# A change to a kernel

A Trainium2 kernel in Tile. Each change is traced through the code before it is run; then its result is given, and at the end why.

## The inputs

From the reference program:

~~~python
D_MODEL = 1024
BATCH = 1
SEQ = 128
DEPTH = 2
DEC_BATCH = 1
DEC_SEQ = 1024
PAST_LEN = 128
GRID_W = 64
N_MIXERS = 2
N_LRU_LAYERS = (DEPTH + 1) // 2
N_SG_LAYERS = DEPTH // 2
LRU_WIDTH = (4 * D_MODEL // 3) // 128 * 128
LRU_HEADS = LRU_WIDTH // 128
LRU_BLOCK = LRU_WIDTH // LRU_HEADS
LRU_C = 8.0
CONV_W = 4
CHUNK = 128
SG_WIDTH = 2 * D_MODEL
SG_GROUPS = 8
SG_GROUP_DIM = SG_WIDTH // SG_GROUPS
N_EXPERTS = 16
EC_FACTOR = 2
EXPERT_FF = D_MODEL
RMS_EPS = 1e-6
POS_BASE = 10000.0
kernel_name = 'hybrid_rglru_sgmlp_ec_diffusion_step'
~~~

The reference program's inputs, by name, type and shape:

~~~text
x_prompt: float32 [1, 128, 1024]
x_sample: float32 [1, 1024, 1024]
state_lru: float32 [1, 1, 2, 1280]
c: float32 [1, 1024]
c_ctx: float32 [1024]
norm1_g: float32 [2, 1024]
norm2_g: float32 [2, 1024]
w_mod: float32 [2, 1024, 6144]
b_mod: float32 [2, 6144]
lru_w_in: float32 [1, 1024, 2560]
lru_conv_w: float32 [1, 4, 1280]
lru_conv_b: float32 [1, 1280]
lru_w_a: float32 [1, 2, 10, 128, 128]
lru_b_a: float32 [1, 2, 1280]
lru_w_x: float32 [1, 2, 10, 128, 128]
lru_b_x: float32 [1, 2, 1280]
lru_lam: float32 [1, 2, 1280]
lru_w_out: float32 [1, 1280, 1024]
sg_w_in: float32 [1, 1024, 4096]
sg_norm_g: float32 [1, 2048]
sg_w_s: float32 [1, 8, 128, 128]
sg_b_s: float32 [1, 8, 128]
sg_w_out: float32 [1, 2048, 1024]
moe_router: float32 [2, 1024, 16]
moe_w_gate: float32 [2, 16, 1024, 1024]
moe_w_up: float32 [2, 16, 1024, 1024]
moe_w_down: float32 [2, 16, 1024, 1024]
final_norm_g: float32 [1024]
~~~

## The kernel

This version passes the check below. Parts that the changes do not touch are left out, as marked.

~~~python
import math
from contextlib import ExitStack
import concourse.bass as bass
import concourse.tile as tile
from concourse import mybir
from concourse._compat import with_exitstack
F32 = mybir.dt.float32
F32R = mybir.dt.float32r
BF = mybir.dt.bfloat16
I32 = mybir.dt.int32
AF = mybir.ActivationFunctionType
OP = mybir.AluOpType
AX = mybir.AxisListType
PSUM = bass.MemoryType.PSUM
DRAM = bass.MemoryType.DRAM
D = 1024
NS = 1024
NP = 128
P = 128
KD = D // P
DEPTH = 2
LW = 1280
NH = LW // P
SGW = 2048
SGG = 8
NE = 16
# ... lines 27 to 29 left out
NCH = 9
W = 1158
WP = W // 3
PCOL = 1027
# ... lines 34 to 44 left out
):
    nc = tc.nc
    V, A, PE, G, SP = nc.vector, nc.scalar, nc.tensor, nc.gpsimd, nc.sync
    def pool_of(es, name, bufs=1, space=None):
        kw = {} if space is None else {"space": space}
        return es.enter_context(tc.tile_pool(name=name, bufs=bufs, reuse_waits="tile", **kw))
    cp = ctx.enter_context(tc.tile_pool(name="cp", bufs=1))
    sm = ctx.enter_context(tc.tile_pool(name="sm", bufs=2))
    dp = ctx.enter_context(tc.tile_pool(name="dp", bufs=1, space=DRAM))
# ... lines 54 to 60 stand in the diff
    mt_d = dp.tile([NCH, P, NK * P], F32, name="mt_d")
    y_d = dp.tile([NS + NP, 512], F32, name="y_d")
    cond = cp.tile([P, KD, 2], F32, name="cond")
    A.dma_start(cond[:, :, 0], c_ctx.rearrange("(p k) -> p k", k=KD))
    A.dma_start(cond[:, :, 1], c.rearrange("o (p k) -> (o p) k", k=KD))
    ident = cp.tile([P, P], F32, name="ident")
    A.dma_start(ident, k_ident)
    sc = cp.tile([P, KD, 32], F32, name="sc")
    V.memset(sc, 0.0)
    A.activation(sc[:, :, 0:2], cond, AF.Silu)
    before = cp.tile([P, P], BF, name="before")
    slot1 = cp.tile([P, P], BF, name="slot1")
    ones = cp.tile([P, P], BF, name="ones")
    V.memset(ones, 1.0)
# ... lines 75 to 80 stand in the diff
        s = sm.tile([P, NCH], F32, tag="rs_s", name="rss" + name)[:, :width]
        A.activation(s, v, AF.Sqrt)
        return v, s
    def rstd_end(out, v, s, width, name):
        r = sm.tile([P, NCH], F32, tag="rs_r", name="rsr" + name)[:, :width]
        V.reciprocal(r, s)
        t = sm.tile([P, NCH], F32, tag="rs_t", name="rst" + name)[:, :width]
        V.tensor_mul(t, r, r)
        V.tensor_mul(t, t, v)
        V.tensor_scalar(t, t, -0.5, 1.5, op0=OP.mult, op1=OP.add)
        V.tensor_mul(out, r, t)
    def split(raw, hi, lo):
        A.copy(hi, raw)
        V.tensor_sub(lo, raw, hi)
# ... lines 95 to 103 stand in the diff
            self.ps = None
        def load(self, k):
            wt = self.wt[k] = self.wpool.tile([P, self.width], F32, tag="wm", name=f"wm{self.id}_{k}",
# ... lines 107 to 169 stand in the diff
        return 1 if ch < 8 else 0
# ... lines 171 to 181 stand in the diff
            self.xnp = carry.tile([P, D], F32, tag="xnp", name=f"xnp{l}")
# ... lines 183 to 189 stand in the diff
            for n in range(2):
                cs = slice(512 * n, 512 * (n + 1))
                V.tensor_mul(t[:, cs], yps[n], self.g1[m][:, cs])
            V.tensor_add(xt, xt, t)
            G.dma_start(x_d[rows(ch), :], xt)
            ss = sm.tile([P, 1], F32, tag="ss", name=f"pss{l}_{ch}")
            A.activation(t, xt, AF.Square, accum_out=ss)
            r = sm.tile([P, 1], F32, tag="rstd", name=f"prstd{l}_{ch}")
            rstd_end(r, *rstd_var(ss, D, 1, f"p{l}_{ch}"), 1, f"p{l}_{ch}")
            xn = self.xn[ch] = self.xnp if ch == 8 else t
            V.tensor_scalar_mul(xn, xt, r)
            if ch < 8:
                G.dma_start(xn_d[rows(ch), :], xn)
        def turn(self, ch):
            l, m, xn = self.l, conds(ch), self.xn.pop(ch)
            s, sh = NORM[l, 2]
            hT = self.hT[ch] = self.pool.tile([P, KD, P], F32, tag="hT", name=f"hT{l}_{ch}")
# ... lines 207 to 213 stand in the diff
        def logits(self, ch):
            l, hT = self.l, self.hT.pop(ch)
            pl = self.ps.tile([P, P], F32, tag="misc", name=f"pl{l}_{ch}", bufs=1)
            for h in range(2):
                for q in range(4):
                    PE.matmul(pl[32 * q:32 * q + 32, :], self.rt[:, 4 * h + q, :], hT[:, 4 * h + q, :],
# ... lines 220 to 222 left out
            pz = self.ps.tile([P, NE], F32, tag="misc", name=f"pz{l}_{ch}", bufs=1)
# ... lines 224 to 242 left out
        V.tensor_reduce(mx, e, axis=AX.X, op=OP.add)
        V.reciprocal(mx, mx)
        V.tensor_tensor(af[:, n0:n1], e, mx[:, :, None].to_broadcast([P, n, NE]), op=OP.mult)
    class Route:
        def __init__(self, l, lg, keep, pool, pspool):
            self.l, self.lg, self.ps = l, lg, pspool
            self.af = keep.tile([P, NCH, NE], F32, name=f"af{l}")
            self.posm = keep.tile([P, 8, NE], F32, name=f"posm{l}")
            self.info = keep.tile([P, 8, NE, 5], BF, name=f"info{l}")
            def small(name, shape, dt=F32):
                return pool.tile(shape, dt, tag="rt_" + name, name=f"{name}{l}", bufs=1)
            self.ex = small("ex", [P, 8, NE])
            self.cands = [small(f"cand{i}", [P, 4, NE]) for i in range(2)]
            self.mask = small("mask", [P, 3, 8, NE], BF)
            self.ge = small("ge", [P, 2, 8, NE], BF)
            self.run = small("run", [P, 9, 2, NE], BF)
            self.need = small("need", [P, NE])
            self.t0 = small("t0", [P, 8, NE])
            self.t1 = small("t1", [P, 8, NE])
# ... lines 262 to 273 left out
                ps = self.ps.tile([P, 3, NE], F32, tag="misc", name=f"cnt{self.l}_{r}", bufs=1)
# ... lines 275 to 279 left out
        def finish(self):
# ... lines 281 to 287 left out
            pp = self.ps.tile([P, 2, 8, NE], F32, tag="tr", name=f"pre{l}")
            PE.matmul(pp, before, ge, start=True, stop=False)
            PE.matmul(pp, ones, run[:, 0:8].rearrange("p c t e -> p t c e"), start=False, stop=True)
            pc = self.ps.tile([P, NE], F32, tag="misc", name=f"cgt{l}", bufs=1)
# ... lines 292 to 304 left out
            V.tensor_copy(info[:, :, :, 3], t0)
            V.tensor_tensor(t0, t0, info[:, :, :, 3], op=OP.subtract)
            V.tensor_copy(info[:, :, :, 4], t0)
# ... lines 308 to 315 stand in the diff
        eh = ExitStack()
# ... lines 317 to 327 stand in the diff
            SP.dma_start(t, win[:, :, kind * LW + P * h:kind * LW + P * (h + 1)])
            raw[kind, h] = t
        def split_w(kind, h):
            r = raw.pop((kind, h))
            wh = wp.tile([P, KD, P], F32R, tag="whi", name=f"wh{kind}_{h}", bufs=2)
            wl = wp.tile([P, KD, P], F32R, tag="wlo", name=f"wl{kind}_{h}", bufs=2)
            split(r, wh, wl)
            ready[kind, h] = wh, wl
        def load_g(h):
            g = graw[h] = wp.tile([P, 4, P], F32, tag="graw", name=f"gr{h}", bufs=1)
            for d in range(2):
                SP.dma_start(g[:, 2 * d], lru_w_a[0, d, h])
                SP.dma_start(g[:, 2 * d + 1], lru_w_x[0, d, h])
        def split_g(h):
            gh = wp.tile([P, 4, P], F32R, tag="ghi", name=f"gh{h}", bufs=1)
            gl = wp.tile([P, 4, P], F32R, tag="glo", name=f"gl{h}", bufs=1)
            split(graw.pop(h), gh, gl)
            return gh, gl
# ... lines 346 to 424 stand in the diff
        lam = par[:, 90:110]
        q = [pp.tile([P, 20], F32, name=f"sp_{i}") for i in range(4)]
        A.activation(q[0], lam, AF.Abs)
        A.activation(q[0], q[0], AF.Exp, scale=-1.0)
# ... lines 429 to 436 left out
        V.tensor_mul(q[2], q[2], q[0])
        V.tensor_scalar(q[3], lam, -1.0, 0.0, op0=OP.mult, op1=OP.max)
        V.tensor_add(q[2], q[2], q[3])
# ... lines 440 to 462 stand in the diff
            wh, wl = ready.pop((kind, h))
            ps = h3(f"pj{kind}_{h}")
            def one(i, k):
                cs = slice(WP * i, WP * (i + 1))
                PE.matmul(ps[:, i, 0:WP], wh[:, k], hi[:, k, cs], start=(k == 0), stop=False)
                PE.matmul(ps[:, i, 0:WP], wh[:, k], lo[:, k, cs], start=False, stop=False)
                PE.matmul(ps[:, i, 0:WP], wl[:, k], hi[:, k, cs], start=False, stop=(k == KD - 1))
# ... lines 470 to 482 left out
        def tmp(tag, name, bufs=1, dt=F32):
            return tp.tile([P, W], dt, tag=tag, name=name, bufs=bufs)
        def conv(h, ps):
# ... lines 486 to 494 left out
            xh = tmp("xh", f"xh{h}", dt=F32R)
            xl = tmp("xl", f"xl{h}", dt=F32R)
            split(xc, xh, xl)
            return xc, xh, xl
        def ri(h, d, j, xh, xl, gh, gl):
            ps = h3(f"ri{h}_{d}_{j}")
            for i in range(3):
                cs = slice(WP * i, WP * (i + 1))
                o = ps[:, i, 0:WP]
                PE.matmul(o, gh[:, 2 * d + j], xh[:, cs], start=True, stop=False)
                PE.matmul(o, gh[:, 2 * d + j], xl[:, cs], start=False, stop=False)
                PE.matmul(o, gl[:, 2 * d + j], xh[:, cs], start=False, stop=True)
# ... lines 507 to 513 stand in the diff
                V.tensor_tensor_scan(*ops, init, op0=OP.mult, op1=OP.add)
            G.tensor_copy(fin[:, n:n + 1], hv[:, NS + NP - 1:NS + NP] if d == 0 else hv[:, NS:NS + 1])
        def gate_out(h, hv, gt):
            V.tensor_add(hv[0][:, 0:NS + NP], hv[0][:, 0:NS + NP], hv[1][:, 0:NS + NP])
            V.tensor_mul(hv[0][:, 0:NS], hv[0][:, 0:NS], gt[:, 0:NS])
            V.tensor_mul(hv[0][:, NS:NS + NP], hv[0][:, NS:NS + NP], gt[:, PCOL:PCOL + NP])
            G.dma_start(hg_d[h], hv[0][:, 0:NS + NP])
# ... lines 521 to 534 stand in the diff
        xb = conv(0, ps)
        gg = split_g(0)
        load_w(0, 1)
        load_g(1)
        last = None
        for h in range(NH):
            more = h + 1 < NH
            xc, xh, xl = xb
# ... lines 543 to 547 left out
            gt = tmp("gt", f"gt{h}", 2)
# ... lines 549 to 551 left out
            ti, tr, tau, pr_, pi_ = {}, {}, {}, {}, {}
# ... lines 553 to 599 left out
            hv = [tmp("ae", f"hv{h}_0", 2)]
            scan(h, 0, hv[0], tau[0], ti[0])
            V.scalar_tensor_tensor(ae[1], ae[1], 1.0, sq[1], op0=OP.add, op1=OP.mult)
            V.tensor_mul(ti[1], ti[1], ae[1])
            def last(h=h, hv=hv, a=tau[1], u=ti[1], gt=gt):
                hv.append(tmp("ae", f"hv{h}_1", 2))
                scan(h, 1, hv[1], a, u)
# ... lines 607 to 622 stand in the diff
        eo = ExitStack()
        op_ = pool_of(eo, "l0o", 2)
        ps3 = pool_of(eo, "l0ps3", 2, PSUM)
        who = op_.tile([P, NH, D], F32R, name="who", bufs=1)
        wlo = op_.tile([P, NH, D], F32R, name="wlo", bufs=1)
# ... lines 628 to 632 left out
        def load_wo(h):
            wor[h] = op_.tile([P, D], F32, tag="wor", name=f"wor{h}", bufs=3)
            SP.dma_start(wor[h], lru_w_out[0, rows(h)])
        def split_hg(ch):
            hh = op_.tile([P, NH, P], F32R, tag="hgh", name=f"hgh{ch}")
            hl = op_.tile([P, NH, P], F32R, tag="hgo", name=f"hgo{ch}")
            split(hgs.pop(ch), hh, hl)
            return hh, hl
# ... lines 641 to 649 stand in the diff
        def mod_load():
# ... lines 651 to 672 stand in the diff
            PE.matmul(yps[:, n], hh[:, h], who[:, h, cs], start=(h == 0), stop=False)
            PE.matmul(yps[:, n], hh[:, h], wlo[:, h, cs], start=False, stop=False)
            PE.matmul(yps[:, n], hl[:, h], who[:, h, cs], start=False, stop=(h == NH - 1))
        def y_of(ch):
            return ps3.tile([P, 2, 512], F32, tag="y", name=f"y0_{ch}")
        for ch in range(8):
# ... lines 679 to 691 left out
            else:
# ... lines 693 to 700 left out
                if ch + 2 < NCH:
                    load_hg(ch + 2)
                post.fetch(ch)
                for h in range(5, NH):
                    ymm(ch, hh, hl, yps, 1, h)
# ... lines 706 to 718 stand in the diff
        work = [lambda n=n, h=h: ymm(8, hh, hl, yps, n, h) for n in range(2) for h in range(NH)]
        for f in work[:7]:
            f()
        post.turn(7)
        for f in work[7:11]:
            f()
        post.logits(7)
        route = Route(0, post.lg, carry, op_, ps3)
# ... lines 727 to 747 stand in the diff
    def sgu_mixer(carry_of):
        NT = NS + NP
        es = ExitStack()
        kp = pool_of(es, "l1k")
        wsh = kp.tile([P, SGG, P], F32R, name="wsh")
        wsl = kp.tile([P, SGG, P], F32R, name="wsl")
        bs = kp.tile([P, SGG], F32, name="bs")
        vss = kp.tile([P, NCH, 4], F32, name="vss")
        vr = kp.tile([P, NCH], F32, name="vr")
        eh = ExitStack()
        hp = pool_of(eh, "l1h")
        hi = hp.tile([P, KD, NT], F32R, name="h1_hi")
        lo = hp.tile([P, KD, NT], F32R, name="h1_lo")
# ... lines 761 to 767 stand in the diff
            for q in range(2):
                r = raw[i, q] = wp.tile([P, 4, 512], F32, tag="wr", name=f"sgr{i}_{q}", bufs=2)
                SP.dma_start(r, win[:, 4 * q:4 * q + 4, 512 * blocks[i]:512 * (blocks[i] + 1)])
        def split_w(i, q):
            th = wp.tile([P, 4, 512], F32R, tag="wh", name=f"sgh{i}_{q}", bufs=4)
            tl = wp.tile([P, 4, 512], F32R, tag="wl", name=f"sgl{i}_{q}", bufs=4)
            split(raw.pop((i, q)), th, tl)
# ... lines 775 to 783 left out
            ps = ps1.tile([P, 4, P], F32, tag="tr", name=f"wsT{h}")
# ... lines 785 to 788 left out
        ps = ps1.tile([P, SGG], F32, tag="tr", name="bsT")
# ... lines 790 to 793 left out
        def fetch(ch):
            xs[ch] = tp.tile([P, D], F32, tag="xt", name=f"x1_{ch}", bufs=4)
            SP.dma_start(xs[ch], x_d[rows(ch), :])
        def norm(ch):
            xt = xs[ch]
            ss = sm.tile([P, 1], F32, tag="ss", name=f"ss1_{ch}")
            j = tp.tile([P, D], F32, tag="hnt", name=f"sq1_{ch}", bufs=2)
            A.activation(j, xt, AF.Square, accum_out=ss)
            r = sm.tile([P, 1], F32, tag="rstd", name=f"rstd1_{ch}")
            rstd_end(r, *rstd_var(ss, D, 1, f"1_{ch}"), 1, f"1_{ch}")
            V.tensor_scalar_mul(xt, xt, r)
        def turn(ch):
            xt, m = xs.pop(ch), conds(ch)
            tmp = tp.tile([P, KD, P], F32, tag="hnt", name=f"hnt1_{ch}", bufs=2)
# ... lines 808 to 814 stand in the diff
            split(tmp, hi[:, :, rows(ch)], lo[:, :, rows(ch)])
        def uv(i, ch):
            b, cs = blocks[i], rows(ch)
            ps = ps1.tile([P, 512], F32, tag="uv", name=f"uv{b}_{ch}", bufs=4)
            for k in range(KD):
                th, tl = ready[i, k // 4]
                PE.matmul(ps, hi[:, k, cs], th[:, k % 4], start=(k == 0), stop=False)
# ... lines 822 to 829 left out
        for ch in (8, 0, 1, 2):
# ... lines 831 to 840 left out
        for ch in range(8):
# ... lines 842 to 849 left out
        for i in range(1, 8):
# ... lines 851 to 857 left out
            if i == 4:
                ss = sm.tile([P, NCH], F32, tag="vss", name="vsum")
# ... lines 860 to 862 left out
        carry = carry_of(1)
        eo = ExitStack()
        op_ = pool_of(eo, "l1o", 2)
        ps3 = pool_of(eo, "l1ps3", 2, PSUM)
# ... lines 867 to 887 left out
        def prep_v(ch, half):
            v = vs[ch]
            for q in (half,):
                cs = slice(D * q, D * (q + 1))
# ... lines 892 to 896 left out
        def sv(ch, g):
            u, (vh, vl) = us[ch], vhl[ch, g // 4]
            cu = slice(256 * g, 256 * (g + 1))
            cs = slice(256 * (g % 4), 256 * (g % 4 + 1))
# ... lines 901 to 910 left out
        def back(ch, q):
            mt, mh, ml = prod[ch]
            pt = ps3.tile([P, 4, P], F32, tag="tr", name=f"mt{ch}_{q}")
# ... lines 914 to 961 left out
            back(0, q)
        for ch in range(NCH):
            first(ch)
# ... lines 965 to 971 stand in the diff
            SP.dma_start(mt, mt_d[ch])
        def load_y(ch):
            t = ye[ch] = op_.tile([P, 512], F32, tag="ye", name=f"yf{ch}")
            SP.dma_start(t, y_d[rows(ch), :])
        def split_m(ch):
            mh = op_.tile([P, NK, P], F32R, tag="mh", name=f"mhb{ch}")
            ml = op_.tile([P, NK, P], F32R, tag="ml", name=f"mlb{ch}")
# ... lines 979 to 989 left out
        for ch in range(8):
# ... lines 991 to 1016 left out
        post.turn(7)
        for f in work[9:13]:
            f()
        post.logits(7)
# ... lines 1021 to 1041 stand in the diff
    def moe(l, post, route, carry):
        es = ExitStack()
        lg, xnp, af, posm, info = post.lg, post.xnp, route.af, route.posm, route.info
        rp = pool_of(es, f"moer{l}")
# ... lines 1046 to 1052 stand in the diff
        gs = rp.tile([P, NE], F32, name=f"gs{l}")
        raws, ws, xg, evac = {}, {}, {}, {}
        S, H, sg, oT = {}, {}, {}, {}
        NPAIR = 12 * NE
        def load(i, parts=1):
            if i >= 3 * NE:
                return
# ... lines 1060 to 1066 stand in the diff
            for q in range(parts):
                SP.dma_start(t[:, :, n * q:n * (q + 1)], src[:, :, n * q:n * (q + 1)])
        def block(n, b):
            i, j = divmod(n, 4)
            return raws[i][:, :, P * (2 * j + b):P * (2 * j + b + 1)]
        def split_hi(n, b):
            if n < NPAIR:
                hi = wp.tile([P, KD, P], F32R, tag="whi", name=f"whi{l}_{n}_{b}", bufs=7)
                A.copy(hi, block(n, b))
                ws[n, b] = [hi]
        def split_lo(n, b):
            if n < NPAIR:
                lo = wp.tile([P, KD, P], F32R, tag="wlo", name=f"wlo{l}_{n}_{b}", bufs=6)
# ... lines 1080 to 1089 left out
        def slots_b(e, ohs):
# ... lines 1091 to 1093 left out
            s = sm.tile([P, 5], F32, tag="sls", name=f"sls{l}_{e}")
            V.tensor_copy(s, ps[:, 0:5])
            V.scalar_tensor_tensor(idxs[:, e:e + 1], s[:, 1:2], 128.0, s[:, 0:1], op0=OP.mult, op1=OP.add)
            V.tensor_reduce(gs[:, e:e + 1], s[:, 2:5], axis=AX.X, op=OP.add)
            xg[e] = tp.tile([P, D], F32, tag="xg", name=f"xg{l}_{e}")
            G.indirect_dma_start(out=xg[e], out_offset=None, in_=xn_d[:, :],
                                 in_offset=bass.IndirectOffsetOnAxis(ap=idxs[:, e:e + 1], axis=0))
# ... lines 1101 to 1107 stand in the diff
            V.tensor_copy(tmp[:, :, P:], pt[:, :, CAPP * e:CAPP * (e + 1)])
            for k in range(KD):
                A.activation(tmp[:, k, 0:P], ps[:, k], AF.Identity, bias=sh2[:, 1, k:k + 1], scale=s2[:, 1, k:k + 1])
            return tmp
        def tokens_c(e, tmp):
# ... lines 1113 to 1121 left out
        gt = rq.tile([P, NE, P], BF, name=f"gt{l}")
# ... lines 1123 to 1132 left out
        pr = psw.tile([P, 512], F32, tag="sl", name=f"rank{l}")
# ... lines 1134 to 1137 left out
        V.tensor_scalar_add(rk, pr[:, 0:NE], 1.0)
        oh = rq.tile([P, NE, CAPP], F32R, name=f"ohp{l}")
        V.tensor_tensor(oh, rk[:, :, None].to_broadcast([P, NE, CAPP]),
                        slot1[:, None, 0:CAPP].to_broadcast([P, NE, CAPP]), op=OP.is_equal)
        og = rq.tile([P, NE, CAPP], F32, name=f"og{l}")
# ... lines 1143 to 1149 stand in the diff
            PE.matmul(ps, xh[:, k], ohf, start=True, stop=False)
            PE.matmul(ps, xl[:, k], ohf, start=False, stop=True)
            A.activation(pt[:, k], ps, AF.Identity, bias=sh2[:, 0, k:k + 1], scale=s2[:, 0, k:k + 1])
        for h in range(2):
            ps = psw.tile([P, 512], F32, tag="sl", name=f"ogT{l}_{h}")[:, 0:P]
            PE.transpose(ps, og[:, 8 * h:8 * h + 8].rearrange("p e s -> p (e s)"), ident)
# ... lines 1156 to 1186 left out
                    sg[e] = tp.tile([P, KD, 144], F32, tag="tmp", name=f"sg{l}_{e}")
# ... lines 1188 to 1195 left out
                    oT[e] = carry.tile([P, KD, P], F32, tag="xnp", name=f"oT{l}_{e}")
# ... lines 1197 to 1200 left out
            ps = psw.tile([P, KD, P], F32, tag="tr", name=f"oTT{l}_{e}")
# ... lines 1202 to 1211 left out
            ps = psw.tile([P, KD, P], F32, tag="tr", name=f"pdT{l}_{h}")
# ... lines 1213 to 1218 left out
            ps = psw.tile([P, 2, 512], F32, tag="tr", name=f"yp{l}_{h}")
# ... lines 1220 to 1225 left out
        hold = {}
        for n in range(NPAIR):
            e, i = divmod(n, 12)
            rest = evacuate(n - 1) if n > 0 else None
            matmuls(n, range(6))
            split_lo(n + 2, 0)
# ... lines 1232 to 1237 stand in the diff
            more = e + 1 < NE
            if i == 0 and e > 0:
                hold["o"] = out_a(e - 1)
            if i == 1:
                if e > 0:
                    out_b(e - 1, hold.pop("o"))
                if more:
                    hold["s"] = slots_a(e + 1)
            if i == 2 and more:
                slots_b(e + 1, hold.pop("s"))
            if e == 8 and i == 4:
# ... lines 1249 to 1256 stand in the diff
                tokens_c(e + 1, hold.pop("t"))
        evacuate(NPAIR - 1)
        ps = out_a(NE - 1)
# ... lines 1260 to 1262 left out
    def finish():
        with ExitStack() as es:
# ... lines 1265 to 1268 left out
            xs, st = {}, {}
            def fetch(ch):
                xs[ch] = pool.tile([P, D], F32, tag="xt", name=f"fx{ch}", bufs=5)
# ... lines 1272 to 1274 left out
            for i in range(NCH + 1):
                if i < NCH:
                    ch = order[i]
                    ss = sm.tile([P, 1], F32, tag="ss", name=f"fss{ch}")
# ... lines 1279 to 1284 left out
                    r = sm.tile([P, 1], F32, tag="rstd", name=f"frstd{ch}")
# ... lines 1286 to 1290 left out
    for l, mixer in enumerate((lru_mixer, sgu_mixer)):
        ec = ExitStack()
        pools = {}
        def carry_of(l):
            pools[l] = ec.enter_context(tc.tile_pool(name=f"carry{l}", bufs=1, reuse_waits="tile", side="right"))
            return pools[l]
        post, route = mixer(carry_of)
# ... lines 1298 to 1305 left out
def _constants():
# ... lines 1307 to 1311 left out
    row = np.arange(16, dtype=f)[:, None] * freq
    col = np.arange(64, dtype=f)[:, None] * freq
    row = np.concatenate([np.sin(row), np.cos(row)], axis=1).astype(f)
    col = np.concatenate([np.sin(col), np.cos(col)], axis=1).astype(f)
# ... lines 1316 to 1327 left out
def kernel(**inputs):
# ... lines 1329 to 1336 left out
    for name in _INS + list(consts):
        a = _np.ascontiguousarray(inputs[name] if name in inputs else consts[name])
        arrays[f"in_{name}_dram"] = a
        args.append(nc.dram_tensor(f"in_{name}_dram", a.shape, _mybir.dt.from_np(a.dtype), kind="ExternalInput").ap())
    for i, (shape, dtype) in enumerate(_OUTS):
        dt = _mybir.dt.from_np(_np.dtype(dtype))
        args.append(nc.dram_tensor(f"out_{i}_dram", shape, dt, kind="ExternalOutput").ap())
# ... lines 1344 to 1347 left out
~~~

## The check

Each version is built for the chip and then run in the instruction-level simulator with its race detector on. The run must end, and the outputs must be finite and agree with the reference within bounds. A version can fail by a data race, a semaphore race, a deadlock, NaN or inf, wrong values, a read of memory that it has not written, or a refusal by the build. The simulator fills memory that was never written with NaN and refuses most reads of bytes that still belong to an earlier tile. Tile gives a tile its slot at its first write; tiles of one tag take their slots in the order in which the code first writes them, while other ready work may be reordered; a deadlock over slots is found when the kernel is built.

## Change 1, to the kernel above

~~~diff
--- before.py
+++ after.py
@@ -54,7 +54,7 @@
     ctx.enter_context(tc.manual_schedule())
     x_d = dp.tile([NS + NP, D], F32, name="x_d")
     xn_d = dp.tile([NS, D], F32, name="xn_d")
-    mod_d = dp.tile([DEPTH, 2, 6 * D], F32, name="mod_d")
+    mod_d = dp.tile([DEPTH, 2, D], F32, name="mod_d")
     hg_d = dp.tile([NH, P, NS + NP], F32, name="hg_d")
     uv_d = dp.tile([NS + NP, 2 * SGW], F32, name="uv_d")
     NK = SGW // P
@@ -75,6 +75,8 @@
     sel = cp.tile([P, NE], F32, name="sel")
     bits = cp.tile([P, 15, 3], I32, name="bits")
     tok_c = cp.tile([P, 8, 2], BF, name="tok_c")
+    NG, ST = 110, 142
+    par = cp.tile([P, 162], F32, name="par")
     def rstd_var(ss, n, width, name):
         v = sm.tile([P, NCH], F32, tag="rs_v", name="rsv" + name)[:, :width]
         V.tensor_scalar(v, ss, 1.0 / n, EPS, op0=OP.mult, op1=OP.add)
@@ -95,9 +97,9 @@
     NORM = {}
     modc = {}
     class Mod:
-        def __init__(self, l, c0, n, wpool, bufs, width=2048):
-            self.width = width
+        def __init__(self, l, c0, n, wpool, bufs, psum, width=2048):
             self.l, self.c0, self.n, self.wpool, self.bufs = l, c0, n, wpool, bufs
+            self.psum, self.width = psum, width
             self.id = f"{l}_{c0 // D}"
             self.src = w_mod[l].rearrange("(p k) n -> p k n", k=KD)
             self.wt = {}
@@ -107,63 +109,68 @@
                                               bufs=self.bufs)[:, :self.n]
             SP.dma_start(wt, self.src[:, k, self.c0:self.c0 + self.n])
         def mul(self, k, groups=None):
+            if self.ps is None:
+                self.ps = self.psum(f"mod{self.id}")
+                self.b = sm.tile([P, 512], F32, tag="modb", name=f"modb{self.id}", bufs=1)
+                G.memset(self.b, 0.0)
+                for t in range(self.n // 512):
+                    c = self.c0 + 512 * t
+                    SP.dma_start(self.b[32 * t:32 * t + 2, :], b_mod[self.l:self.l + 1, c:c + 512].broadcast_to([2, 512]))
             wt = self.wt[k]
             for t in range(self.n // 512) if groups is None else groups:
                 PE.matmul(self.ps[32 * t:32 * t + 32, :], sc[:, k, :], wt[:, 512 * t:512 * (t + 1)],
                           start=(k == 0), stop=(k == KD - 1))
-        def store(self):
-            l, n = self.l, self.n // 16
-            ev = sm.tile([P, 512], F32, tag="modev", name=f"modev{self.id}", bufs=1)
-            A.copy(ev[:n], self.ps[:n])
+        def end(self):
+            n = self.n // 16
+            self.ev = self.b
+            V.tensor_add(self.ev[:n], self.ps[:n], self.b[:n])
             for t in range(self.n // 512):
                 c = self.c0 + 512 * t
-                G.dma_start(mod_d[l, :, c:c + 512], ev[32 * t:32 * t + 2, :])
-            self.todo = []
-            for a in range(self.c0 // D, (self.c0 + self.n) // D):
-                if a in (2, 5):
+                if c // D == 2:
+                    SP.dma_start(mod_d[self.l, :, c - 2 * D:c - 2 * D + 512], self.ev[32 * t:32 * t + 2, :])
+        def cols(self):
+            n, a0 = self.n // 16, self.c0 // D
+            pt = self.psum(f"modT{self.id}").rearrange("p (q r) -> p q r", q=4)
+            for q in range(4):
+                PE.transpose(pt[:, q, 0:n], self.ev[:n, P * q:P * (q + 1)], ident[:n, :n])
+            for a in range(a0, a0 + self.n // D):
+                if a == 2:
                     continue
-                t = modc[l, a] = cp.tile([P, 2, KD], F32, name=f"modc{l}_{a}")
-                cs = slice(D * a, D * (a + 1))
-                for m in range(2):
-                    G.dma_start(t[:, m], mod_d[l, m, cs].rearrange("(p k) -> p k", k=KD))
-                b = sm.tile([P, KD], F32, tag="modb", name=f"modb{l}_{a}")
-                G.dma_start(b, b_mod[l, cs].rearrange("(p k) -> p k", k=KD))
-                self.todo.append((t, b))
-        def bias(self):
-            for t, b in self.todo:
-                for m in range(2):
-                    V.tensor_add(t[:, m], t[:, m], b)
-    def norm_cols(l, i, gt):
+                t = modc[self.l, a] = cp.tile([P, 2, KD], F32, name=f"modc{self.l}_{a}")
+                for h in range(2):
+                    r = 32 * (2 * (a - a0) + h)
+                    V.tensor_copy(t[:, :, 4 * h:4 * h + 4], pt[:, :, r:r + 2].rearrange("p q m -> p m q"))
+    def norm_cols(l, i):
         a = 0 if i == 1 else 3
         s = cp.tile([P, 2, KD], F32, name=f"ns_{l}_{i}")
         for m in range(2):
-            V.scalar_tensor_tensor(s[:, m], modc[l, a + 1][:, m], 1.0, gt, op0=OP.add, op1=OP.mult)
+            V.scalar_tensor_tensor(s[:, m], modc[l, a + 1][:, m], 1.0, par[:, NG + 16 * (i - 1) + 8 * l:][:, :KD],
+                                   op0=OP.add, op1=OP.mult)
         NORM[l, i] = s, modc[l, a]
-    def norm_g(g, name):
-        gt = cp.tile([P, KD], F32, name=f"ng_{name}")
-        A.dma_start(gt, g.rearrange("(p k) -> p k", k=KD))
-        return gt
     def gate_rows(l, pool):
         out = []
-        b = pool.tile([P, D], F32, tag="yt", name=f"g1b{l}")
-        G.dma_start(b, bass.AP(tensor=b_mod.tensor, offset=b_mod.offset + l * 6 * D + 2 * D, ap=[[0, P], [1, D]]))
         for m in range(2):
             t = pool.tile([P, D], F32, tag=f"g1_{m}", name=f"g1_{l}_{m}", bufs=1)
-            G.dma_start(t, mod_d[l, m:m + 1, 2 * D:3 * D].broadcast_to([P, D]))
-            V.tensor_add(t, t, b)
+            SP.dma_start(t, mod_d[l, m:m + 1, :].broadcast_to([P, D]))
             out.append(t)
         return out
-    g2c = {}
-    def gate2_cols(l, pool, ps):
-        r = pool.tile([3 * KD, P], F32, tag="g2r", name=f"g2r{l}", bufs=1)
-        G.dma_start(r[0:2 * KD], mod_d[l, :, 5 * D:6 * D].rearrange("m (j p) -> m j p", p=P))
-        G.dma_start(r[2 * KD:3 * KD], b_mod[l, 5 * D:6 * D].rearrange("(j p) -> j p", p=P))
-        PE.transpose(ps, r, ident[:3 * KD, :3 * KD])
-        t = cp.tile([P, 3, KD], F32, name=f"g2c{l}")
-        V.tensor_copy(t.rearrange("p a b -> p (a b)"), ps)
-        for m in range(2):
-            V.tensor_add(t[:, m], t[:, m], t[:, 2])
-        g2c[l] = t
+    class Pos:
+        def __init__(self, pool, tag):
+            self.pick = pool.tile([16, NS], F32R, name="pick", bufs=1)
+            G.dma_start(self.pick, k_pick)
+            row = pool.tile([16, 512], F32, name="row", tag=tag, bufs=2)
+            SP.dma_start(row, k_row)
+            self.hi = pool.tile([16, 512], F32R, name="row_hi", bufs=1)
+            self.lo = pool.tile([16, 512], F32R, name="row_lo", bufs=1)
+            split(row, self.hi, self.lo)
+            self.col = pool.tile([P, 512], F32, name="col", bufs=1)
+            SP.dma_start(self.col, k_col)
+        def mul(self, ch, ps):
+            PE.matmul(ps, self.pick[:, rows(ch)], self.hi, start=True, stop=False)
+            PE.matmul(ps, self.pick[:, rows(ch)], self.lo, start=False, stop=True)
+        def add(self, xt, ps):
+            V.tensor_add(xt[:, 0:512], xt[:, 0:512], ps)
+            V.tensor_add(xt[:, 512:], xt[:, 512:], self.col)
     def rows(ch):
         return slice(ch * P, (ch + 1) * P)
     def conds(ch):
@@ -171,11 +178,11 @@
     def load_router(l, pool):
         rt = pool.tile([P, KD, 32], F32, name=f"rt{l}", bufs=1)
         G.memset(rt, 0.0)
-        G.dma_start(rt[:, :, 0:NE], moe_router[l].rearrange("(p k) e -> p k e", k=KD))
+        G.dma_start(rt[:, :, 0:NE], moe_router[l].rearrange("(k p) e -> p k e", p=P))
         return rt
     class Post:
-        def __init__(self, l, pool, pspool, carry):
-            self.l, self.pool, self.ps = l, pool, pspool
+        def __init__(self, l, pool, pspool, carry, pos=None):
+            self.l, self.pool, self.ps, self.pos = l, pool, pspool, pos
             self.g1 = gate_rows(l, pool)
             self.rt = load_router(l, pool)
             self.lg = carry.tile([P, NCH, NE], F32, name=f"lg{l}")
@@ -183,7 +190,14 @@
             self.xt, self.xn, self.hT = {}, {}, {}
         def fetch(self, ch):
             xt = self.xt[ch] = self.pool.tile([P, D], F32, tag="xt", name=f"pxt{self.l}_{ch}")
-            SP.dma_start(xt, x_d[rows(ch), :])
+            if self.pos is None:
+                SP.dma_start(xt, x_d[rows(ch), :])
+                return
+            SP.dma_start(xt, x_prompt[0] if ch == 8 else x_sample[0, rows(ch)])
+            if ch < 8:
+                ps = self.ps.tile([P, 4, P], F32, tag="tr", name=f"pos{ch}").rearrange("p a b -> p (a b)")
+                self.pos.mul(ch, ps)
+                self.pos.add(xt, ps)
         def residual(self, ch, yps):
             l, m, xt = self.l, conds(ch), self.xt.pop(ch)
             t = self.pool.tile([P, D], F32, tag="yt", name=f"pyt{l}_{ch}")
@@ -207,7 +221,7 @@
             for h in range(2):
                 ps = self.ps.tile([P, 4, P], F32, tag="tr", name=f"ptr{l}_{ch}_{h}")
                 for k in range(4):
-                    PE.transpose(ps[:, k], xn[:, 4 * h + k::KD], ident)
+                    PE.transpose(ps[:, k], xn[:, P * (4 * h + k):P * (4 * h + k + 1)], ident)
                 for k in range(4):
                     j = 4 * h + k
                     A.activation(hT[:, j], ps[:, k], AF.Identity, bias=sh[:, m, j:j + 1], scale=s[:, m, j:j + 1])
@@ -308,8 +322,6 @@
     def lru_mixer(carry_of):
         es = ExitStack()
         kp = pool_of(es, "l0k")
-        par = kp.tile([P, 110], F32, name="par")
-        st = kp.tile([P, 20], F32, name="st")
         fin = kp.tile([P, 20], F32, name="fin")
         sp4 = kp.tile([P, 20], F32, name="sp4")
         sp8n = kp.tile([P, 20], F32, name="sp8n")
@@ -317,11 +329,8 @@
         hp = pool_of(eh, "l0h")
         hi = hp.tile([P, KD, W], F32R, name="hn_hi")
         lo = hp.tile([P, KD, W], F32R, name="hn_lo")
-        for t in (hi, lo):
-            for a in (NS, NS + 3 + NP):
-                G.memset(t[:, :, a:a + 3].bitcast(F32), 0.0)
         wp = pool_of(eh, "l0w")
-        win = lru_w_in[0].rearrange("(p k) n -> p k n", k=KD)
+        win = lru_w_in[0].rearrange("(k p) n -> p k n", p=P)
         raw, ready, graw = {}, {}, {}
         def load_w(kind, h):
             t = wp.tile([P, KD, P], F32, tag="wraw", name=f"win{kind}_{h}", bufs=2)
@@ -346,79 +355,63 @@
         e1 = ExitStack()
         pp = pool_of(e1, "l0p")
         ps1 = pool_of(e1, "l0ps1", 1, PSUM)
-        mod0 = Mod(0, 0, 2 * D, wp, 2)
-        mod0.ps = ps1.tile([P, 512], F32, name="mod0")
+        pos = Pos(pp, "hnt")
+        mod0 = Mod(0, 0, 2 * D, wp, 2, lambda name: ps1.tile([P, 512], F32, tag="mod", name=name))
+        hT = pp.tile([P, KD, NS + NP], F32, name="hT0")
         xs = {}
         def fetch_x(ch):
-            xs[ch] = pp.tile([P, D], F32, tag="xt", name=f"x{ch}", bufs=3)
+            xs[ch] = pp.tile([P, D], F32, tag="xt", name=f"x{ch}", bufs=5)
             SP.dma_start(xs[ch], x_prompt[0] if ch == 8 else x_sample[0, rows(ch)])
-        row16 = pp.tile([16, 512], F32, name="row16")
-        SP.dma_start(row16, k_row)
-        pick = pp.tile([16, NS], F32, name="pick")
-        SP.dma_start(pick, k_pick)
-        col = pp.tile([P, 512], F32, name="col")
-        SP.dma_start(col, k_col)
-        for ch in range(3):
+        for ch in range(5):
             fetch_x(ch)
-        pr = pp.tile([110, P], F32, name="pr")
-        A.dma_start(pr[0:40], lru_conv_w[0].rearrange("k (h p) -> (k h) p", p=P))
-        A.dma_start(pr[40:50], lru_conv_b[0].rearrange("(h p) -> h p", p=P))
-        A.dma_start(pr[50:70], lru_b_a[0].rearrange("d (h p) -> (d h) p", p=P))
-        A.dma_start(pr[70:90], lru_b_x[0].rearrange("d (h p) -> (d h) p", p=P))
-        A.dma_start(pr[90:110], lru_lam[0].rearrange("d (h p) -> (d h) p", p=P))
-        sr = pp.tile([20, P], F32, name="sr")
-        A.dma_start(sr, state_lru[0, 0].rearrange("d (h p) -> (d h) p", p=P))
-        cf = [pp.tile([P, P], F32, tag="cf", name=f"cf{i}", bufs=2) for i in range(2)]
+        pr = [pp.tile([P, P], F32, name=f"pr{i}") for i in range(2)]
+        for i, a, b, src in (
+            (0, 0, 40, lru_conv_w[0].rearrange("k (h p) -> (k h) p", p=P)),
+            (0, 40, 50, lru_conv_b[0].rearrange("(h p) -> h p", p=P)),
+            (0, 50, 70, lru_b_a[0].rearrange("d (h p) -> (d h) p", p=P)),
+            (0, 70, 90, lru_b_x[0].rearrange("d (h p) -> (d h) p", p=P)),
+            (0, 90, 110, lru_lam[0].rearrange("d (h p) -> (d h) p", p=P)),
+            (1, 0, 16, norm1_g.rearrange("l (k p) -> (l k) p", p=P)),
+            (1, 16, 32, norm2_g.rearrange("l (k p) -> (l k) p", p=P)),
+            (1, 32, 52, state_lru[0, 0].rearrange("d (h p) -> (d h) p", p=P)),
+        ):
+            A.dma_start(pr[i][a:b], src)
+        cf = [pp.tile([P, P], F32, name=f"cf{i}") for i in range(2)]
         A.dma_start(cf[0], k_before)
         A.dma_start(cf[1], k_slot)
         A.dma_start(sel, k_sel)
         A.dma_start(bits, k_bits)
         tokf = pp.tile([P, 8, 2], F32, name="tokf")
         A.dma_start(tokf, k_tok)
-        ng = {(l, i): norm_g(g[l], f"{l}_{i}") for l in range(DEPTH) for i, g in ((1, norm1_g), (2, norm2_g))}
-        hT = pp.tile([P, KD, NS + NP], F32, name="hT0")
-        stats = {}
-        def enter(ch):
-            xt = xs[ch]
-            if ch < 8:
-                pe = ps1.tile([P, 512], F32, tag="pos", name=f"pos{ch}", bufs=2)
-                PE.matmul(pe, pick[:, rows(ch)], row16, start=True, stop=True)
-                V.tensor_add(xt[:, 0:512], xt[:, 0:512], pe)
-                V.tensor_add(xt[:, 512:], xt[:, 512:], col)
-            G.dma_start(x_d[rows(ch), :], xt)
-            xn = pp.tile([P, D], F32, tag="xn", name=f"xn0_{ch}", bufs=2)
-            ss = sm.tile([P, 1], F32, tag="ss", name=f"ss0_{ch}")
-            A.activation(xn, xt, AF.Square, accum_out=ss)
-            stats[ch] = xn, *rstd_var(ss, D, 1, f"0_{ch}")
-        def turned(ch):
-            xn, v, s = stats.pop(ch)
-            r = sm.tile([P, 1], F32, tag="rstd", name=f"rstd0_{ch}")
-            rstd_end(r, v, s, 1, f"0_{ch}")
-            V.tensor_scalar_mul(xn, xs.pop(ch), r)
-            ps = ps1.tile([P, KD, P], F32, tag="tr", name=f"tr0_{ch}", bufs=2)
-            for k in range(KD):
-                PE.transpose(ps[:, k], xn[:, k::KD], ident)
-            A.copy(hT[:, :, rows(ch)], ps)
-        for ch in range(NCH + 1):
-            if ch < NCH:
-                enter(ch)
-            if ch > 0:
-                turned(ch - 1)
-                if ch + 2 < NCH:
-                    fetch_x(ch + 2)
-        for k in range(KD):
-            mod0.load(k)
-            mod0.mul(k)
+        ssx = sm.tile([P, NCH], F32, tag="ssx", name="ssx", bufs=1)
+        rx = sm.tile([P, NCH], F32, tag="rx", name="rx", bufs=1)
+        junk = pp.tile([P, W], F32, tag="hnt", name="junk", bufs=2)[:, :D]
+        for g in range(3):
+            cs = slice(3 * g, 3 * g + 3)
+            for ch in range(3 * g, 3 * g + 3):
+                if ch < 8:
+                    pe = ps1.tile([P, 512], F32, tag="pos", name=f"pos{ch}", bufs=2)
+                    pos.mul(ch, pe)
+                    pos.add(xs[ch], pe)
+                A.activation(junk, xs[ch], AF.Square, accum_out=ssx[:, ch:ch + 1])
+            rstd_end(rx[:, cs], *rstd_var(ssx[:, cs], D, 3, f"0_{g}"), 3, f"0_{g}")
+            for ch in range(3 * g, 3 * g + 3):
+                xt = xs.pop(ch)
+                V.tensor_scalar_mul(xt, xt, rx[:, ch:ch + 1])
+                ps = ps1.tile([P, KD, P], F32, tag="tr", name=f"tr0_{ch}", bufs=2)
+                for k in range(KD):
+                    PE.transpose(ps[:, k], xt[:, P * k:P * (k + 1)], ident)
+                A.copy(hT[:, :, rows(ch)], ps)
+                if ch + 5 < NCH:
+                    fetch_x(ch + 5)
+            if g == 1:
+                for k in range(2):
+                    mod0.load(k)
         load_w(1, 0)
-        load_w(0, 0)
-        load_g(0)
-        mod0.store()
-        pt = ps1.tile([P, 110], F32, tag="pos", name="prT", bufs=2)
-        PE.transpose(pt, pr, ident[:110, :110])
-        V.tensor_copy(par, pt)
-        pt = ps1.tile([P, 20], F32, tag="pos", name="stT", bufs=2)
-        PE.transpose(pt, sr, ident[:20, :20])
-        V.tensor_copy(st, pt)
+        for i, a, n in ((0, 0, 110), (1, 110, 52)):
+            pt = ps1.tile([P, 512], F32, tag="pos", name=f"prT{i}", bufs=2)[:, :n]
+            PE.transpose(pt, pr[i][:n], ident[:n, :n])
+            V.tensor_copy(par[:, a:a + n], pt)
         V.tensor_copy(before, cf[0])
         V.tensor_copy(slot1, cf[1])
         V.tensor_copy(tok_c, tokf)
@@ -440,23 +433,36 @@
         V.tensor_scalar_mul(sp4, q[2], 4.0)
         V.tensor_scalar_mul(sp8n, q[2], -8.0)
         split_w(1, 0)
-        mod0.bias()
-        norm_cols(0, 1, ng[0, 1])
+        for k in range(KD):
+            mod0.mul(k)
+            if k + 2 < KD:
+                mod0.load(k + 2)
+        load_w(0, 0)
+        load_g(0)
+        mod0.end()
+        mod0.cols()
+        norm_cols(0, 1)
         s1, sh1 = NORM[0, 1]
         for k in range(KD):
-            tmp = pp.tile([P, NS + NP], F32, tag="hnt", name=f"hnt{k}", bufs=2)
-            for a, b, o, m in ((0, NS, 0, 1), (NS, NS + NP, PCOL, 0)):
+            tmp = pp.tile([P, W], F32, tag="hnt", name=f"hnt{k}", bufs=2)
+            if k < 2:
+                for a in (NS, NS + 3 + NP):
+                    G.memset(tmp[:, a:a + 3], 0.0)
+            for c, a, n, m in ((0, 0, NS, 1), (NS, PCOL, NP, 0)):
                 f = dict(bias=sh1[:, m, k:k + 1], scale=s1[:, m, k:k + 1])
-                A.activation(hi[:, k, o:o + b - a], hT[:, k, a:b], AF.Identity, **f)
-                V.tensor_scalar(tmp[:, a:b], hT[:, k, a:b], f["scale"], f["bias"], op0=OP.mult, op1=OP.add)
-                V.tensor_sub(lo[:, k, o:o + b - a], tmp[:, a:b], hi[:, k, o:o + b - a])
+                src = hT[:, k, c:c + n]
+                if k % 2:
+                    A.activation(tmp[:, a:a + n], src, AF.Identity, **f)
+                else:
+                    V.tensor_scalar(tmp[:, a:a + n], src, f["scale"], f["bias"], op0=OP.mult, op1=OP.add)
+            A.copy(hi[:, k], tmp)
+            V.tensor_sub(lo[:, k], tmp, hi[:, k])
         e1.close()
         tp = pool_of(eh, "l0t")
         e2 = ExitStack()
         ps2 = pool_of(e2, "l0ps2", 1, PSUM)
-        mods = [Mod(0, 2 * D, 2 * D, wp, 2), Mod(0, 4 * D, D, wp, 2)]
-        for i, m in enumerate(mods):
-            m.ps = ps2.tile([P, 512], F32, name=f"modps0_{i}")
+        mods = [Mod(0, c0, n, wp, 2, lambda name: ps2.tile([P, 512], F32, tag="mod", name=name, bufs=2))
+                for c0, n in ((2 * D, 2 * D), (4 * D, D))]
         def h3(name):
             return ps2.tile([P, 3, 512], F32, tag="h3", name=name, bufs=2)
         def proj(kind, h, fill=()):
@@ -507,7 +513,7 @@
             return ps
         def scan(h, d, hv, a, u):
             n = 10 * d + h
-            for c0, c1, o, init in ((0, NS, 0, st[:, n:n + 1]), (PCOL, PCOL + NP, NS, 0.0)):
+            for c0, c1, o, init in ((0, NS, 0, par[:, ST + n:ST + n + 1]), (PCOL, PCOL + NP, NS, 0.0)):
                 ops = [hv[:, o:o + c1 - c0], a[:, c0:c1], u[:, c0:c1]]
                 if d == 1:
                     ops = [x[:, ::-1] for x in ops]
@@ -521,14 +527,18 @@
         queue = [(m, k) for m in mods for k in range(KD)]
         for i in range(2):
             queue[i][0].load(queue[i][1])
+        ended = []
         def mod_step():
+            if ended:
+                ended.pop().cols()
             if queue:
                 m, k = queue.pop(0)
                 m.mul(k)
                 if len(queue) > 1:
                     queue[1][0].load(queue[1][1])
                 if k == KD - 1:
-                    m.store()
+                    m.end()
+                    ended.append(m)
         ps = proj(1, 0)
         split_w(0, 0)
         load_w(1, 1)
@@ -607,16 +617,14 @@
                 gate_out(h, hv, gt)
             if h == NH - 1:
                 last()
-        while queue:
+        while queue or ended:
             mod_step()
-        ft = ps2.tile([P, 512], F32, name="finT", tag="modps0_0")[:20, :P]
+        ft = ps2.tile([P, 512], F32, name="finT", tag="mod", bufs=2)[:20, :P]
         PE.transpose(ft, fin, ident)
         fo = sm.tile([20, P], F32, tag="fo", name="fo", bufs=1)
         V.tensor_copy(fo, ft)
         G.dma_start(new_state[0, 0].rearrange("d (h p) -> (d h) p", p=P), fo)
-        for m in mods:
-            m.bias()
-        norm_cols(0, 2, ng[0, 2])
+        norm_cols(0, 2)
         e2.close()
         eh.close()
         carry = carry_of(0)
@@ -641,9 +649,11 @@
         for h in range(3):
             load_wo(h)
         load_hg(0)
-        post = Post(0, op_, ps3, carry)
-        mods = [Mod(1, 0, 2 * D, op_, 3), Mod(1, 2 * D, 2 * D, op_, 3)]
-        late = [Mod(0, 5 * D, D, op_, 3), Mod(1, 4 * D, D, op_, 3)]
+        post = Post(0, op_, ps3, carry, Pos(op_, "yt"))
+        def modp(name):
+            return ps3.tile([P, 512], F32, tag="modp", name=name, bufs=1)
+        mods = [Mod(1, 0, 2 * D, op_, 2, modp), Mod(1, 2 * D, 2 * D, op_, 2, modp)]
+        late = [Mod(0, 5 * D, D, op_, 2, modp), Mod(1, 4 * D, D, op_, 2, modp)]
         nxt = split_hg(0)
         loads = [(m, k) for m in mods + late for k in range(KD)]
         queue = [(m, k) for m in mods for k in range(KD)]
@@ -651,22 +661,18 @@
             if loads:
                 m, k = loads.pop(0)
                 m.load(k)
-        def mod_mul(m, k, groups=None):
-            if m.ps is None:
-                m.ps = ps3.tile([P, 512], F32, tag="modp", name=f"modps{m.id}", bufs=1)
-            m.mul(k, groups)
-        def mod_end(m):
-            m.store()
-            pend.append(m)
+        ended = []
         def mod_step():
+            if ended:
+                ended.pop().cols()
             if queue:
                 m, k = queue.pop(0)
-                mod_mul(m, k)
+                m.mul(k)
                 mod_load()
                 if k == KD - 1:
-                    mod_end(m)
-        pend = []
-        for _ in range(3):
+                    m.end()
+                    ended.append(m)
+        for _ in range(2):
             mod_load()
         def ymm(ch, hh, hl, yps, n, h):
             cs = slice(512 * n, 512 * (n + 1))
@@ -706,13 +712,9 @@
                 mod_step()
                 post.logits(ch - 1)
             post.residual(ch, (yps[:, 0], yps[:, 1]))
-            while pend:
-                pend.pop(0).bias()
-        while queue:
+        while queue or ended:
             mod_step()
-        while pend:
-            pend.pop(0).bias()
-        norm_cols(1, 1, ng[1, 1])
+        norm_cols(1, 1)
         post.fetch(8)
         hh, hl = nxt
         yps = y_of(8)
@@ -727,21 +729,23 @@
         route.start()
         work = work[11:]
         def late_mul(m, k, t):
-            mod_mul(m, k, (t,))
+            if ended:
+                ended.pop().cols()
+            m.mul(k, (t,))
             if t == 1:
                 mod_load()
                 if k == KD - 1:
-                    mod_end(m)
+                    m.end()
+                    ended.append(m)
         work += [lambda m=m, k=k, t=t: late_mul(m, k, t) for m in late for k in range(KD) for t in range(2)]
         work.insert(10, lambda: post.residual(8, (yps[:, 0], yps[:, 1])))
         work.insert(20, lambda: post.turn(8))
         work.insert(22, lambda: post.logits(8))
         drive(work, route.rounds())
-        for m in pend:
-            m.bias()
-        norm_cols(1, 2, ng[1, 2])
+        for m in ended:
+            m.cols()
+        norm_cols(1, 2)
         route.finish()
-        gate2_cols(0, op_, ps3.tile([P, 3 * KD], F32, tag="misc", name="g2T0", bufs=1))
         eo.close()
         es.close()
         return post, route
@@ -761,7 +765,7 @@
         wp = pool_of(eh, "l1w")
         tp = pool_of(eh, "l1t")
         ps1 = pool_of(eh, "l1ps1", 2, PSUM)
-        win = sg_w_in[0].rearrange("(p k) n -> p k n", k=KD)
+        win = sg_w_in[0].rearrange("(k p) n -> p k n", p=P)
         blocks = (4, 5, 6, 7, 0, 1, 2, 3)
         raw, ready, xs = {}, {}, {}
         def load_w(i):
@@ -808,7 +812,7 @@
             for h in range(2):
                 ps = ps1.tile([P, 4, P], F32, tag="tr", name=f"tr1_{ch}_{h}")
                 for k in range(4):
-                    PE.transpose(ps[:, k], xt[:, 4 * h + k::KD], ident)
+                    PE.transpose(ps[:, k], xt[:, P * (4 * h + k):P * (4 * h + k + 1)], ident)
                 for k in range(4):
                     j = 4 * h + k
                     A.activation(tmp[:, j], ps[:, k], AF.Identity, bias=sh1[:, m, j:j + 1], scale=s1[:, m, j:j + 1])
@@ -965,7 +969,7 @@
         ea.close()
         pb = pool_of(eo, "l1b", 2)
         post = Post(1, pb, ps3, carry)
-        late = Mod(1, 5 * D, D, pb, 3, D)
+        late = Mod(1, 5 * D, D, pb, 3, lambda name: ps3.tile([P, 512], F32, tag="modp", name=name, bufs=1), D)
         ye, again = {}, {}
         def load_m(ch):
             mt = again[ch] = op_.tile([P, NK, P], F32, tag="mt", name=f"mtb{ch}")
@@ -1021,21 +1025,19 @@
         route = Route(1, post.lg, carry, pb, ps3)
         route.start()
         def late_mul(k, t):
-            if late.ps is None:
-                late.ps = ps3.tile([P, 512], F32, tag="modp", name="modps1_5", bufs=1)
             late.mul(k, (t,))
             if t == 1:
                 if k + 3 < KD:
                     late.load(k + 3)
                 if k == KD - 1:
-                    late.store()
+                    late.end()
         work = work[13:] + [lambda k=k, t=t: late_mul(k, t) for k in range(KD) for t in range(2)]
         work.insert(4, lambda: post.residual(8, (ye.pop(8), yps)))
         work.insert(14, lambda: post.turn(8))
         work.insert(16, lambda: post.logits(8))
         drive(work, route.rounds())
         route.finish()
-        gate2_cols(1, pb, ps3.tile([P, 3 * KD], F32, tag="misc", name="g2T1", bufs=1))
+        late.cols()
         eo.close()
         es.close()
         return post, route
@@ -1046,7 +1048,7 @@
         wp = pool_of(es, f"moew{l}")
         psw = pool_of(es, f"moeps{l}", 1, PSUM)
         s2, sh2 = NORM[l, 2]
-        g2 = g2c[l]
+        g2 = modc[l, 5]
         pt = rp.tile([P, KD, NE * CAPP], F32, name=f"pt{l}")
         ohg = rp.tile([P, 2, P], F32, name=f"ohg{l}")
         idxs = rp.tile([P, NE], I32, name=f"idx{l}")
@@ -1060,7 +1062,7 @@
             e, which = divmod(i, 3)
             t = raws[i] = wp.tile([P, KD, FF], F32, tag="raw", name=f"raw{l}_{i}", bufs=3)
             if which < 2:
-                src = (moe_w_gate, moe_w_up)[which][l, e].rearrange("(p k) f -> p k f", k=KD)
+                src = (moe_w_gate, moe_w_up)[which][l, e].rearrange("(k p) f -> p k f", p=P)
             else:
                 src = moe_w_down[l, e].rearrange("(j p) d -> p j d", p=P)
             n = FF // parts
@@ -1101,7 +1103,7 @@
         def tokens_a(e):
             ps = psw.tile([P, KD, P], F32, tag="tr", name=f"xgT{l}_{e}")
             for k in range(KD):
-                PE.transpose(ps[:, k], xg[e][:, k::KD], ident)
+                PE.transpose(ps[:, k], xg[e][:, P * k:P * (k + 1)], ident)
             return ps
         def tokens_b(e, ps):
             tmp = tp.tile([P, KD, 144], F32, tag="tmp", name=f"tmp{l}_{e}")
@@ -1143,7 +1145,7 @@
         V.tensor_tensor(og, oh.bitcast(F32), afp[:, :, None].to_broadcast([P, NE, CAPP]), op=OP.mult)
         xh = rq.tile([P, KD, P], F32R, name=f"xph{l}")
         xl = rq.tile([P, KD, P], F32R, name=f"xpl{l}")
-        split(xnp.rearrange("t (p k) -> t k p", k=KD), xh, xl)
+        split(xnp.rearrange("t (k p) -> t k p", p=P), xh, xl)
         for k in range(KD):
             ps = psw.tile([P, 2, 512], F32, tag="mm", name=f"ptp{l}_{k}", bufs=2)[:, 0, 0:NE * CAPP]
             ohf = oh.rearrange("p e s -> p (e s)")
@@ -1232,6 +1234,8 @@
             split_hi(n + 2, 1)
             if rest:
                 rest()
+            if i == 8 and e + 1 < NE:
+                hold["x"] = tokens_a(e + 1)
             matmuls(n, range(6, KD))
             split_lo(n + 2, 1)
             split_hi(n + 3, 0)
@@ -1249,8 +1253,6 @@
                 hold["p"] = prompt_a(0)
             if e == 8 and i == 5:
                 prompt_b(0, hold.pop("p"))
-            if more and i == 8:
-                hold["x"] = tokens_a(e + 1)
             if more and i == 9:
                 hold["t"] = tokens_b(e + 1, hold.pop("x"))
             if more and i == 10:
~~~

### Trace

1. The diff in order.
- `mod_d` shrinks to `[DEPTH, 2, D]`. `par` moves to `cp` with 162 columns (`NG, ST = 110, 142`).
- `Mod`: `psum` callback; bias tile `b` (tag `modb`, bufs=1); `end`/`cols` replace `store`/`bias`.
- `norm_cols` reads `par`; `gate_rows` reads the small `mod_d`; `gate2_cols` goes.
- New `Pos`: `pick`, `row`, `row_hi`, `row_lo`, `col`. `Post.fetch` rebuilds x from the inputs.
- Feature layout goes from `(p k)` to `(k p)` in router, `win`, MoE weights, `xnp` and the transposes.
- Layer 0 entry: the memsets of `hi`/`lo` pads go; `xt` bufs 3 to 5; statistics in groups of three; `tmp` becomes `[P, W]`, tag `hnt`, bufs=2.
- `ps2` tag `mod` bufs=2; `wm` in `l0o` 3 to 2; `ended` lists.
- Layer 1 `late`; `tokens_a` moves between the two matmul halves.

2. `mod_d`. Only `c // D == 2` stores, at `c - 2 * D`: c=2048 goes to 0:512 and c=2560 to 512:1024. `gate_rows` reads `mod_d[l, m:m + 1, :]`, exactly these 1024 columns. Writers are `Mod(0, 2*D, 2*D)`, drained by `while queue or ended` before `Post(0)`, and `Mod(1, 2*D, 2*D)`, long before `Post(1)`. It is a pool tile, so the read waits for the store. Closed.

3. `par`. Rows 0:110 of `pr[0]` fill columns 0:110. `pr[1]` holds 16+16+20 = 52 rows, filling 110:162. `norm_cols(1, 2)` reads 110+16+8 = 134 to 142; state starts at 142 and d=1, h=9 reads 161. Both transposes and copies come before `norm_cols(0, 1)`. The indices agree.

4. `Mod`. Is `b` fully written before the full-row add? `G.memset(self.b, 0.0)` covers it, then rows 32t and 32t+1 are loaded. `sc` is 32 wide, so all rows of `ps` in `[:n]` are written. `cols` puts `ev[r, 128q + p]` at `pt[p, q, r]`; with r = 32(2(a-a0)+h)+m the column is 128(4h+q)+p, stored at `t[:, m, 4h+q]`, which is the `(k p)` order. The transposed rows number 128 or 64, both within `ident[:n, :n]`. VectorE takes one PSUM input in each instruction. Legal.

5. Does the single `modb` slot deadlock? The next `Mod` memsets its `b` in its first `mul`, after `ended.pop().cols()` in `mod_step` and in `late_mul`. `mod0` calls `cols` before `mods` start. Layer 1's `late` starts after `for m in ended: m.cols()`. Every release stands earlier in the code. The one-buffer `modp` is likewise read by `end` before `modT` is written, and `modT` is evacuated before the next `ps`.

6. PSUM. `ps1`: mod 1 + pos 2 + tr 2x2 = 7 banks. `ps2`: mod 2 + h3 2x3 = 8. `ps3` of layer 0, from the printed tags: y 4 + tr 2 + misc 1 + modp 1 = 8. All within eight.

7. `wm` with two slots in `l0o`: two loads ahead, then each step runs `m.mul(k)` and only then `mod_load()`. Load 2 waits for mul 0, which stands before it. For `mod0`, loads 0 and 1, then `mul(k)` and `load(k + 2)`. No cycle. `xt` with five slots: `fetch_x(5)` follows the transposes of x0; the last is `fetch_x(8)` at ch=3. No cycle either.

8. `Pos`. `G.dma_start(self.pick, k_pick)` casts to float32r, which the Trainium skill's DMA page allows only from GpSimd; that is the issuer. `row` is split into hi and lo, and both products go to one PSUM group with `start` on the first. `Post.fetch` skips the addition for ch 8, as does the entry loop. Row and yt/hnt tiles differ in size, but a tag takes the largest size. Closed.

9. SBUF at layer 0 entry, bytes per partition. hi and lo: 74112. `l0w`: 8192+16384+6144+16384 = 47104. `l0p`: pick 4096, row_hi/lo and col 6144, hnt 2x4632 = 9264, hT 36864, xt 20480, pr and cf 2048, tokf 64, q 320 = 79280. Sum 200496. `cp` is about 4188, `sm` about 3300 and `l0k` 240, giving about 208224 against about 208 KiB. It fits, with about 4.6 KB left. The old `l0p` was 77184, so growth is about 2 KB.
In `l0o`, Pos adds 10240 while `wm` gives back 8192 and `g2r` 512; growth is small.

10. Layout. Transposes take `xn[:, P*k:P*(k+1)]`, so partition p of block k is feature 128k+p. `rt`, both `win`, gate/up weights and `xnp` use `(k p)`, and `modc` does too. `w_mod` with `cond` stays `(p k)` on both sides. Consistent.

11. The `tmp` loop. The pads of `hi` and `lo` were cleared directly; now they come from `tmp`. Writes per k: `tmp[:, 0:1024]` and `tmp[:, 1027:1155]`. Pads 1024:1027 and 1155:1158 are written only under `if k < 2:` by `G.memset(tmp[:, a:a + 3], 0.0)`. Then `A.copy(hi[:, k], tmp)` and `V.tensor_sub(lo[:, k], tmp, hi[:, k])` read all 1158 columns.
- k=0: `hnt0`, pads zeroed, all 1158 columns written.
- k=1: `hnt1`, the other slot, likewise.
- k=2: `pp.tile(...)` makes a new tile `hnt2`. With two slots it takes a slot freed by an earlier tile, that of `hnt0`. The vector write covers 0:1024 and 1027:1155; the six pad columns are not written by `hnt2`.

12. Can something else write those six columns for k=2..7? The `tensor_scalar`/`activation` use n=1024 at 0 and n=128 at 1027. Nothing else names `tmp`. On the bare chip the zeros of `hnt0` would remain, so the values would come out right; that is evidently the purpose of `k < 2`. But the check works by tile: most reads of bytes that still belong to an earlier tile are refused, such as that of `A.copy`. Columns 1024:1027 of `hnt2` still belong to `hnt0`. The `A.copy` of k=2 reads them on every schedule, as does the subtraction after it.

13. Is it a race as well? Slot reuse waits for the release of `hnt0`, hence after its memset, copy and subtraction. The accesses are ordered, so ownership alone is at fault.

14. The rest. `junk` is one tile written nine times on ScalarE, and only its first 1024 columns. `scan` reads `par[:, ST + n]`, filled. `tokens_a` at i=8 still precedes `tokens_b` at i=9, through the same `hold["x"]`. `finT` takes tag `mod` after the last `cols`. None of these is met earlier.

15. Weighing. Bookkeeping, layout, PSUM and slot order hold. One fault is certain: from k=2 on, `A.copy(hi[:, k], tmp)` reads pad columns that this tile never wrote and that hold an earlier tile's zeros. It comes early, in the layer 0 entry, before any output. The forecast is a refused read of another tile's bytes.

Verdict before the run: it reads memory that it has not written, or goes out of bounds (chance of passing: 10 in 100).

### Result

The version read memory that it had not written, or went out of bounds.

~~~text
RuntimeError: Attempt to read data for sbuf tensor hnt2_477 (id: 79) accessed memory that's potentially conflicting with
  - hnt0_463 (line 447, id: 77)
~~~

## Trying a fix

Step 12 found this fault: the message's reader `hnt2_477` (id 79) is the tile of k=2, and `hnt0_463` (id 77, line 447) is the k=0 tile whose slot it takes. This repair writes both pads in every `tmp`, so the `k < 2` guard goes.

~~~diff
--- before.py
+++ after.py
@@ -446,7 +446,6 @@
         for k in range(KD):
             tmp = pp.tile([P, W], F32, tag="hnt", name=f"hnt{k}", bufs=2)
-            if k < 2:
-                for a in (NS, NS + 3 + NP):
-                    G.memset(tmp[:, a:a + 3], 0.0)
+            for a in (NS, NS + 3 + NP):
+                G.memset(tmp[:, a:a + 3], 0.0)
             for c, a, n, m in ((0, 0, NS, 1), (NS, PCOL, NP, 0)):
                 f = dict(bias=sh1[:, m, k:k + 1], scale=s1[:, m, k:k + 1])
~~~

Each `tmp` now gets 3 + 1024 + 3 + 128 = 1158 columns written before `A.copy` and `V.tensor_sub` read it whole, so no byte of `hnt0` remains. The memsets wait for the slot's release like the other writes, and no space is added. The remaining risk is a fault that this early stop hid, in the new `Mod`, `Pos` or the layer 1 paths; steps 2 to 10 found none there, so a pass is likely. Chance of passing: 85 in 100.

The patched version passed the check.

The run confirms that the guard on the pad memsets was the only bar to passing; the patched version was not run on a chip. The patch cures the fault: each `tmp` now writes every byte that its readers take. It gives up the saving of twelve small memsets, two for each of k=2 to 7. The fault could also be mended by giving `hi` and `lo` back their own pad memsets and confining the copy and the subtraction to the columns that `tmp` writes, as before the change; that was not run.

## Why change 1 failed

The check's own rule decides: most reads of bytes that still belong to an earlier tile are refused, that of `A.copy` here among them, whatever value they hold. Before the change `tmp` was `[P, NS + NP]` and fully written, and the pads of `hi` and `lo` had their own `G.memset`. On a chip (not run) the old zeros would likely still stand in the slot, since nothing else writes those columns, so only the checker objects.

The trace in hindsight. Steps 11 and 12 decided it, and they hold. Step 14's "None of these is met earlier" does not hold for `junk`, which is written before the `tmp` loop, though it does no harm there. Recounted: 74112 + 47104 + 79280 = 200496 bytes, the old `l0p` at 77184, seven banks in `ps1`. The whole-SBUF total in step 9 adds approximate sums for `cp` and `sm`, and the `ps3` count in step 6 uses printed tags only. The pass of the patched version settles, for the check, the doubts over SBUF space, `modb` and `modp` slots, `par` indices and the layout. The trace named no second fault, and the run showed none.

To carry over. When pad zeroing moves into a rotating tile and is done only for the first `bufs` trips, compare each later tile's written columns with the columns its readers take: zeros left in the slot belong to the earlier tile, and the check refuses most such reads.
